# A change to a kernel

A Trainium2 kernel in Tile. Each change is traced through the code before it is run; then its result is given, and at the end why.

## The inputs

From the reference program:

~~~python
D_MODEL = 1024
BATCH = 1
SEQ = 1024
DEPTH = 1
GRID_W = 64
HEAD_DIM = 64
D_MIX = D_MODEL
C_WIDTH = D_MIX // 4
A_WIDTH = ((D_MIX - C_WIDTH) // 2 // HEAD_DIM) * HEAD_DIM
B_WIDTH = D_MIX - C_WIDTH - A_WIDTH
A_HEADS = A_WIDTH // HEAD_DIM
B_HEADS = B_WIDTH // HEAD_DIM
NA_KH = 8
NA_KW = 16
POOL_WINDOWS = (2, 4, 8, 16)
N_POOL_GROUPS = 4
POOL_CH = C_WIDTH // N_POOL_GROUPS
R_W = 32
R_A = 32
R_G = 64
DECAY_SCALE = math.exp(-0.5)
GN_EPS = 64e-5
IN_WIDTH = 3 * A_WIDTH + 3 * B_WIDTH + R_W + R_A + R_G + C_WIDTH
N_GROUPS = 4
EXPERTS_PER_GROUP = 8
N_EXPERTS = N_GROUPS * EXPERTS_PER_GROUP
TOP_K = 2
D_EXPERT = 512
MOE_BLOCK = 128
ALPHA = (2 * DEPTH) ** 0.25
BETA = (8 * DEPTH) ** -0.25
LN_EPS = 1e-5
NEG_INF = -1e30
kernel_name = "hybrid_natten_rwkv7_pool_hmoe_encoder"
~~~

The reference program's inputs, by name, type and shape:

~~~text
x: float32 [1, 1024, 1024]
c: float32 [1, 1024]
w_mod: float32 [1, 1024, 6144]
b_mod: float32 [1, 6144]
w_in: float32 [1, 1024, 2688]
na_rpb: float32 [1, 6, 15, 31]
rw_conv: float32 [1, 3, 1152]
rw_w0: float32 [1, 2, 384]
rw_w_up: float32 [1, 2, 32, 384]
rw_a0: float32 [1, 2, 384]
rw_a_up: float32 [1, 2, 32, 384]
rw_g_up: float32 [1, 64, 384]
rw_k_k: float32 [1, 384]
rw_k_a: float32 [1, 384]
rw_r_k: float32 [1, 6, 64]
rw_gn_gain: float32 [1, 384]
rw_gn_bias: float32 [1, 384]
pool_w: float32 [1, 4, 64, 64]
pool_scale: float32 [1, 256]
w_out: float32 [1, 1024, 1024]
ln1_gain: float32 [1, 1024]
ln1_bias: float32 [1, 1024]
ln2_gain: float32 [1, 1024]
ln2_bias: float32 [1, 1024]
moe_w_group: float32 [1, 1024, 4]
moe_b_group: float32 [1, 4]
moe_w_expert: float32 [1, 1024, 32]
moe_b_expert: float32 [1, 32]
moe_w_gate: float32 [1, 32, 1024, 512]
moe_w_up: float32 [1, 32, 1024, 512]
moe_w_down: float32 [1, 32, 512, 1024]
~~~

## The kernel

This version passes the check below. Parts that the changes do not touch are left out, as marked.

~~~python
import itertools
import math
from contextlib import ExitStack, nullcontext
import numpy as np
import concourse.bass as bass
import concourse.tile as tile
from concourse import mybir
F32 = mybir.dt.float32
F32R = mybir.dt.float32r
I32 = mybir.dt.int32
AF = mybir.ActivationFunctionType
OP = mybir.AluOpType
AX = mybir.AxisListType
PSUM = bass.MemoryType.PSUM
DRAM = bass.MemoryType.DRAM
D = 1024
S = 1024
NH = 384
# ... lines 19 to 21 left out
ALPHA = 2.0 ** 0.25
LN_EPS = 1e-5
GN_EPS = 64e-5
NB, NPRE, NX, NY, NP = 3, 3, 4, 3, 50
NEG = -1e30
_CONST_COLS = {}
def _consts():
    blocks = []
    pos = 0
    def add(name, a):
        nonlocal pos
        a = np.asarray(a, np.float32)
        assert a.shape[0] == 128
        _CONST_COLS[name] = (pos, a.shape[1])
        blocks.append(a)
        pos += a.shape[1]
# ... lines 38 to 68 left out
    cs = np.clip(q - 8, 0, 48)
    add("colmask", np.where((kc >= cs) & (kc < cs + 16), 0.0, NEG))
    t = np.arange(S)
    ed = np.zeros((128, 2, 16), np.float32)
    iv = np.zeros((128, 2), np.float32)
    for g, win in enumerate((2, 4, 8, 16)):
        lo = np.clip(t - win // 2, 0, S - 1)
        hi = np.clip(t + win // 2 - 1, 0, S - 1)
        rc = (1.0 / (hi - lo + 1)).astype(np.float32)
        rows = slice(64 * (g % 2), 64 * (g % 2) + 64)
        ed[rows, g // 2, :8] = rc[:8]
        ed[rows, g // 2, 8:] = rc[-8:]
        iv[rows, g // 2] = 1.0 / win
    add("pedge", ed.reshape(128, 32))
    add("pinv", iv)
    add("iota128", np.broadcast_to(np.arange(128), (128, 128)))
# ... lines 85 to 91 stand in the diff
    add("m3", np.broadcast_to((128 * np.arange(8)[:, None] + np.array([0, 32, 64])).reshape(1, 24), (128, 24)))
    add("before", np.broadcast_to(2 * np.arange(1, 16) + (3 - NPRE), (128, 15)))
    return np.ascontiguousarray(np.concatenate(blocks, axis=1))
XTB, WAT, WMB, UB, WB = 2, (3, 5, 7), 3, 2, 3
NPE, UACT, AHEAD = 2, 1, 2
_CONSTS = _consts()
_NCOL = _CONSTS.shape[1]
# ... lines 99 to 105 stand in the diff
F0, FS, SOLVE, INV, OUT = 17, ((1,), (1,), (1, 0)), 2, 13, 1
W0 = 3
class Builder:
    def __init__(self, nc, I, out):
        self.nc, self.I, self.out = nc, I, out
    def setup(self):
        nc, tc, I = self.nc, self.tc, self.I
        self.cp = self.ctx.enter_context(tc.tile_pool(name="cp", bufs=1))
        self.dram = self.ctx.enter_context(tc.tile_pool(name="dram", bufs=1, space=DRAM))
        cst = self.cst
        nc.sync.dma_start(cst[:, 0:256], I["consts"][:, 0:256])
        self.C = {k: cst[:, a:a + n] for k, (a, n) in _CONST_COLS.items()}
        self.C["iota32"] = self.C["iota128"][:, 0:32]
        eps = self.cp.tile([128, 4], F32, name="eps")
        nc.vector.memset(eps[:, 0:1], LN_EPS)
        nc.vector.memset(eps[:, 1:2], GN_EPS)
        nc.vector.memset(eps[:, 2:3], 0.0)
        self.eps = eps
    def columns(self):
        nc, I = self.nc, self.I
# ... lines 126 to 144 left out
        self.fc = self.cp.tile([128, 2, 3, 16], F32, name="fc")
    def split(self, pool, src, shape, tag, bufs, eng=None):
# ... lines 147 to 170 left out
    def mod_acc(self, pool, c0, n, acc, bufs, eng=None):
        nc, I = self.nc, self.I
# ... lines 173 to 180 left out
    def phase1(self):
        nc, tc, I, C = self.nc, self.tc, self.I, self.C
        ident = C["ident"]
        dt = lambda n, *s: self.dram.tile(list(s), F32, name=n)
        hd = self.hd = dt("hd", 18, 128, S)
        self.wd = dt("wd", 2, 3, 128, 2, 1040)
        self.zrd, self.bkd = dt("zrd", 3, 2, 128, 2048), dt("bkd", 3, 2, 128, 2048)
        self.vtd, self.bgd = dt("vtd", 3, 64, 16, 128), dt("bgd", 3, 128, 2, S)
        pool = lambda n, bufs=1, **k: tc.tile_pool(name=n, bufs=bufs, reuse_waits="tile", **k)
        with ExitStack() as ctx:
# ... lines 191 to 197 left out
            with pool("xs", 2, side="right") as xs:
# ... lines 199 to 204 left out
                bc = xs.tile([128, 2, 8], F32, name="bc", bufs=1)
# ... lines 206 to 227 left out
                pgs = [[ps.tile([128, 512], F32, name="pg", bufs=4) for _ in range(2)] for _ in range(2)]
                pgs.append([ps.tile([128, 512], F32, name="pt", bufs=3) for _ in range(2)])
                m1 = xs.tile([128, 2, 8], F32, name="m1", bufs=1)
                after = got.ins
                def modulate(k):
                    wm = xs.tile([128, 2, 8, 128], F32, name="wm", bufs=WMB)
                    acc = xs.tile([128, 2, 128], F32, name="acc")
# ... lines 235 to 251 left out
                    for i in range(2):
                        x, sh, sc = xnT[i][:, k, :], m1[:, 0, k:k + 1], m1[:, 1, k:k + 1]
# ... lines 254 to 283 left out
            def gemm(c0, evac):
                wh, wl = self.load_w(wp, c0)
                for nh in range(2):
                    pg = ps.tile([128, 512], F32, name="pg", bufs=4)
# ... lines 288 to 290 left out
            def heads(first, hp, part=(1, 0, 2)):
                for i in part:
                    h = st.tile([128, S], F32, name="h")
                    gemm(NH * (first + i) + 128 * hp,
                         lambda nh, ns, pg: nc.scalar.activation(h[:, ns], pg, AF.Copy,
                                                                 scale=0.125 if first + i == 0 else 1.0))
                    nc.sync.dma_start(hd[3 * (first + i) + hp], h)
            with pool("lb", side="right") as lb:
# ... lines 299 to 301 left out
                def done(n, evac, also=None):
# ... lines 303 to 329 left out
    def layer_norm(self, pool, src, dst, act=False):
# ... lines 331 to 343 left out
    def norm_rows(self, pool, src, sums, junk, dst, gain, bias, alone, out_sum):
        nc, n = self.nc, -1.0 / D
        mv = pool.tile([128, 4], F32, name="mv", bufs=6)
        if sums.shape[1] == 2:
            nc.vector.tensor_scalar(mv[:, 0:1], sums[:, 0:1], sums[:, 1:2], n, op0=OP.add, op1=OP.mult)
        else:
            nc.vector.tensor_scalar(mv[:, 0:1], sums, n, None, op0=OP.mult)
        nc.scalar.activation(junk, src, AF.Square, bias=mv[:, 0:1], accum_out=mv[:, 1:2])
        nc.scalar.activation(mv[:, 2:3], mv[:, 1:2], AF.Sqrt, bias=self.eps[:, 0:1], scale=1.0 / D)
        nc.vector.reciprocal(mv[:, 3:4], mv[:, 2:3])
        if alone:
            for h in range(2):
                c = slice(512 * h, 512 * h + 512)
                nc.vector.scalar_tensor_tensor(dst[:, c], src[:, c], mv[:, 0:1], gain[:, c], op0=OP.add, op1=OP.mult)
                nc.vector.scalar_tensor_tensor(dst[:, c], dst[:, c], mv[:, 3:4], bias[:, c], op0=OP.mult, op1=OP.add,
                                               accum_out=out_sum[:, h:h + 1] if out_sum is not None else None)
            return
        nc.vector.tensor_mul(mv[:, 1:2], mv[:, 0:1], mv[:, 3:4])
        nc.scalar.activation(dst, src, AF.Identity, bias=mv[:, 1:2], scale=mv[:, 3:4])
        nc.gpsimd.tensor_mul(dst, dst, gain)
        if out_sum is None:
            nc.vector.tensor_add(dst, dst, bias)
        else:
            nc.vector.scalar_tensor_tensor(dst, dst, 1.0, bias, op0=OP.mult, op1=OP.add, accum_out=out_sum)
    def mod_rest(self, mr, ps):
        nc, C = self.nc, self.C
        for i in range(4):
            for q in range(4):
                c0 = 2048 + 1024 * i + 256 * q
                acc = mr.tile([128, 256], F32, name="acc2")
# ... lines 374 to 383 left out
        nc, C = self.nc, self.C
# ... lines 385 to 409 left out
        for nh in range(2):
# ... lines 411 to 418 left out
        nc, I = self.nc, self.I
# ... lines 420 to 429 left out
        R = slice
# ... lines 431 to 434 left out
    def low_rank(self, lb, nh, pg):
        nc, ns, al = self.nc, slice(512 * nh, 512 * nh + 512), slice(32, 64)
# ... lines 437 to 445 left out
        nc.scalar.activation(t, pg, AF.Tanh, scale=0.5)
# ... lines 447 to 451 left out
    def lora(self, ps, lb):
        nc, C = self.nc, self.C
        for d in range(2):
            sig = lb.tile([128, 8, NH], F32, name="sig")
            for tt in range(8):
                pg = ps.tile([128, NH], F32, name="pg", bufs=4)
# ... lines 458 to 481 left out
    def natten_bias(self):
        nc, tc, I = self.nc, self.tc, self.I
        self.rpbd = self.dram.tile([90, 64, 128], F32, name="rpbd")
        with tc.tile_pool(name="rp", bufs=1) as rp:
# ... lines 486 to 490 left out
    def natten(self, hp, at, ps):
        nc, tc, C = self.nc, self.tc, self.C
        bank = self.bank
        bias = at.tile([128, 15, 64], F32, name="bias")
# ... lines 495 to 508 left out
                nc.tensor.transpose(pt[:, 128 * j:128 * j + 128], vT[:, 128 * c:128 * c + 128], C["ident"])
# ... lines 510 to 546 left out
                        nc.tensor.transpose(pt[:, 128 * j:128 * j + 128], p[:, 128 * (g + j):128 * (g + j) + 128], C["ident"])
# ... lines 548 to 569 left out
        nc, C = self.nc, self.C
# ... lines 571 to 584 left out
        nc.scalar.activation(sq, k, AF.Square, scale=self.kk_c[:, hp:hp + 1])
# ... lines 586 to 597 left out
        for nh in range(2):
# ... lines 599 to 612 left out
                nc.tensor.transpose(pv[:, 128 * j:128 * j + 128], v[:, 128 * tt:128 * tt + 128], C["ident"])
# ... lines 614 to 646 left out
        for nh in range(2):
# ... lines 648 to 661 left out
        nc, C = self.nc, self.C
# ... lines 663 to 684 left out
    def rwkv_solve(self, am, rp, first=False):
        nc, C = self.nc, self.C
# ... lines 687 to 701 left out
        T = rp.tile([128, 32, 32], F32, name="T")
# ... lines 703 to 717 left out
    def rwkv_inverse(self, am, t, rp, tp, ps):
        nc, C = self.nc, self.C
# ... lines 720 to 722 left out
        tt = tp.tile([128, 16, 2, 64], F32, name="tt", bufs=2)
# ... lines 724 to 737 left out
        for g in range(4):
            lo, y1 = self.lo, self.y1
# ... lines 740 to 743 left out
            py = ps.tile([128, 4, 64], F32, name="g")
# ... lines 745 to 758 left out
    def rwkv_scan(self, hp, am, tt, rp, ps, after, yp=None):
        nc, C = self.nc, self.C
# ... lines 761 to 777 left out
                    nc.tensor.transpose(pk[:, j], bk[:, j], C["ident"])
# ... lines 779 to 782 left out
        def direction(d):
# ... lines 784 to 814 left out
            for step in range(16):
# ... lines 816 to 819 left out
                fc = self.fc[:, d, hp, 4 * g + j:4 * g + j + 1]
# ... lines 821 to 869 left out
    def rwkv_out(self, hp, y, rp, ps, to=None):
        nc, C = self.nc, self.C
# ... lines 872 to 887 left out
        for nh in range(2):
            ns = slice(512 * nh, 512 * nh + 512)
# ... lines 890 to 895 left out
                self.gate = nc.tensor.transpose(pt[:, j], y[:, 4 * nh + j], C["ident"]).ins
# ... lines 897 to 904 left out
    def phase3_weights(self, p3, wp, mk):
        nc, I = self.nc, self.I
# ... lines 907 to 912 left out
        self.rows = p3.tile([128, 3, D], F32, name="rows")
# ... lines 914 to 922 left out
    def phase3(self, p3, wo, mk, ps):
        nc, tc, I, C = self.nc, self.tc, self.I, self.C
        rows = self.rows
        with ExitStack() as ctx:
            def first(x, **k):
                p = ctx.enter_context(tc.tile_pool(name=f"w{x}", bufs=1, reuse_waits="tile", **k))
# ... lines 929 to 933 left out
            wk = ctx.enter_context(tc.tile_pool(name="wk", bufs=2, reuse_waits="tile"))
# ... lines 935 to 937 left out
            def load(tt):
                ts = slice(128 * tt, 128 * tt + 128)
# ... lines 940 to 949 left out
            def project(tt):
# ... lines 951 to 961 left out
                sm = wk.tile([128, 4], F32, name="sm", bufs=4)
                for nh in range(2):
                    ns = slice(512 * nh, 512 * nh + 512)
                    pg = ps.tile([128, 512], F32, name="pg")
# ... lines 966 to 970 left out
                    nc.vector.scalar_tensor_tensor(t[:, ns], t[:, ns], ALPHA, pg, op0=OP.mult, op1=OP.add,
                                                   accum_out=sm[:, nh:nh + 1])
# ... lines 973 to 976 left out
            def norms(tt, x1, sm, cum):
                ts = slice(128 * tt, 128 * tt + 128)
# ... lines 979 to 989 left out
                        nc.tensor.transpose(pt[:, j], u[:, 128 * k:128 * k + 128], C["ident"])
                    nc.scalar.copy(uT[kh], pt)
                pl = ps.tile([128, 36], F32, name="pg" if tt >= PLG else "pl")
# ... lines 993 to 995 left out
            done = []
# ... lines 997 to 1006 left out
    def expert_parts(self, x, w, parts):
        for i in parts:
            src = self.I[("moe_w_gate", "moe_w_up", "moe_w_down")[i]][0, x]
            yield w[i], src.rearrange("(p k) n -> p k n", k=8) if i < 2 else src.rearrange("(j p) n -> p j n", p=128)
    def expert_load(self, x, w, parts):
        for dst, src in self.expert_parts(x, w, parts):
            self.nc.sync.dma_start(dst, src)
    def route_tile(self, tt, pl, cum, wk, ps):
        nc, C = self.nc, self.C
        V = nc.vector
        ix, pos, mx, ge = (self.rs[n] for n in ("ix", "pos", "mx", "ge"))
# ... lines 1018 to 1020 left out
        def first_max(src, n, m, i):
# ... lines 1022 to 1024 left out
            V.tensor_tensor_reduce(out=c, in0=c, in1=iota[:, 0:n], scale=1.0, scalar=1e30, op0=OP.add, op1=OP.min,
                                   accum_out=i)
# ... lines 1027 to 1030 left out
        pen = tile(4, "pen")
# ... lines 1032 to 1058 left out
        for j in range(2):
            c = tile(32, "c32")
            V.tensor_tensor_reduce(out=c, in0=pc[:, 0:32], in1=oh[j], scale=1.0, scalar=0.0, op0=OP.mult, op1=OP.add,
                                   accum_out=pos[:, j, tt:tt + 1])
# ... lines 1063 to 1070 left out
    def router(self, tc):
        nc, I = self.nc, self.I
        self.rtc = tc
        with ExitStack() as ctx:
            p = ctx.enter_context(tc.tile_pool(name="rt", bufs=1))
            ps = ctx.enter_context(tc.tile_pool(name="psr", bufs=2, space=PSUM))
            self.expert_load(2, (self.wg[2], self.wu[2], self.wd[2]), range(3))
            self.route(p, ps)
    def route(self, p, ps):
        nc, C = self.nc, self.C
        n = [0]
        def T(*shape, dt=F32):
            n[0] += 1
            return p.tile([128, *shape], dt, name=f"rt{n[0]}")
        V = nc.vector
        S1 = V.tensor_single_scalar
        bc = lambda a, m: a[:, :, None].to_broadcast([128, a.shape[1], m])
# ... lines 1088 to 1093 stand in the diff
        nbi = T(33, dt=I32)
        V.tensor_copy(nbi, cnt)
        S1(nbi, nbi, 127, op=OP.add)
        S1(nbi, nbi, 7, op=OP.arith_shift_right)
        nA, nV, hot, nB, key = T(33), T(33), T(33), T(33), T(33)
        V.tensor_copy(nA, nbi)
        V.tensor_scalar(hot, cnt, 128.0, None, op0=OP.is_gt)
        V.scalar_tensor_tensor(nA, C["kbase"], 0.0, nA, op0=OP.is_ge, op1=OP.add)
        V.scalar_tensor_tensor(nA, nA, 1.0, hot, op0=OP.subtract, op1=OP.mult)
        V.tensor_sub(nV, nA, hot)
        V.scalar_tensor_tensor(key, cnt, -32.0, C["kbase"], op0=OP.mult, op1=OP.add)
        V.scalar_tensor_tensor(nB, cnt, 0.0, hot, op0=OP.is_gt, op1=OP.subtract)
        V.scalar_tensor_tensor(nB, C["kbase"], NPRE - 0.5, nB, op0=OP.is_gt, op1=OP.mult)
        tot = T(2)
# ... lines 1108 to 1114 left out
        V.tensor_reduce(col(3), w[E], axis=AX.X, op=OP.add)
        V.tensor_scalar(col(5), col(3), 2.0, float(3 - NPRE) + 4096.0, op0=OP.mult, op1=OP.add)
        V.scalar_tensor_tensor(col(5), hot[E, 32:33], -4096.0, col(5), op0=OP.mult, op1=OP.add)
        oh = T(32)
        V.tensor_scalar(oh[E], C["ident"][E, 0:32], col(5), None, op0=OP.mult)
        pz = ps.tile([128, 512], F32, name="pg", bufs=4)
        nc.tensor.matmul(pz[0:32, 96:128], C["ones"][E, 0:32], oh[E], start=True, stop=True)
        di, dj = T(16, dt=I32), T(16, dt=I32)
        row, un = T(16), T(16)
        V.tensor_copy(di, fl(self.rs["pos"]))
        S1(dj, di, 127, op=OP.bitwise_and)
        V.tensor_copy(row, dj)
        ohr, ohs = T(16, 128), T(16, 128, dt=F32R)
        for j in range(16):
            last = nc.gpsimd.tensor_scalar(ohr[:, j], C["iota128"], row[:, j:j + 1], None, op0=OP.is_equal)
            nc.scalar.activation(ohs[:, j], ohr[:, j], AF.Copy, scale=C["orow1"][:, j:j + 1])
        S1(di, di, 7, op=OP.arith_shift_right)
        V.tensor_copy(un, di)
# ... lines 1133 to 1140 stand in the diff
        V.tensor_reduce(col(1), w[E], axis=AX.X, op=OP.add)
        V.tensor_scalar(w[E, 0:15], C["before"][E], col(1), None, op0=OP.is_le)
        V.tensor_reduce(col(2), w[E, 0:15], axis=AX.X, op=OP.add)
        V.scalar_tensor_tensor(col(2), col(2), tot[E, 0:1], col(1), op0=OP.min, op1=OP.add)
        V.tensor_scalar(w[E], pz[E, 96:128], col(1), None, op0=OP.is_le)
        V.tensor_reduce(col(1), w[E], axis=AX.X, op=OP.add)
        V.scalar_tensor_tensor(col(2), col(1), float(NPRE), col(2), op0=OP.add, op1=OP.add)
        V.scalar_tensor_tensor(col(2), col(2), ec(3), ec(2), op0=OP.mult, op1=OP.add)
        V.scalar_tensor_tensor(q[E, 6:7], col(0), 1.0, ec(4), op0=OP.add, op1=OP.subtract)
        V.scalar_tensor_tensor(q[E, 7:8], col(3), 1.0, ec(4), op0=OP.add, op1=OP.subtract)
# ... lines 1151 to 1153 left out
        V.scalar_tensor_tensor(col(4), col(7), 64.0, col(6), op0=OP.mult, op1=OP.add)
        oh = T(32)
        V.tensor_scalar(oh[E], C["ident"][E, 0:32], col(4), None, op0=OP.mult)
        nc.tensor.matmul(pz[:, 64:96], C["ones"][E], oh[E], start=True, stop=True)
        pos, m8 = T(8), T(8)
# ... lines 1159 to 1164 stand in the diff
        pa, mm = T(16), T(16)
        V.tensor_reduce(pa, ohe, axis=AX.X, op=OP.add)
        V.tensor_copy(di, pa)
        S1(dj, di, 63, op=OP.bitwise_and)
        V.tensor_copy(pa, dj)
        S1(di, di, 6, op=OP.arith_shift_right)
# ... lines 1171 to 1175 left out
        blk = T(16, NP, dt=F32R)
        V.tensor_tensor(blk, bc(pa, NP), C["iota128"][:, None, 0:NP].to_broadcast([128, 16, NP]), op=OP.is_equal)
        pi = ps.tile([128, 512], F32, name="pg", bufs=4)
        for j in range(16):
            nc.tensor.matmul(pi[:, 0:NP], ohs[:, j], blk[:, j], start=j == 0, stop=j == 15)
# ... lines 1181 to 1183 left out
        V.tensor_scalar(ex[E], ty[E], 1.0, None, op0=OP.min)
        V.scalar_tensor_tensor(ty[E], ex[E], ec(1), ty[E], op0=OP.mult, op1=OP.add)
        ohp, ohn = T(8, NP), T(NP)
        V.tensor_tensor(ohp[E], C["iota128"][E, None, 0:NP].to_broadcast([32, 8, NP]),
                        pos[E, :, None].to_broadcast([32, 8, NP]), op=OP.is_equal)
        V.tensor_tensor(ohp[E], ohp[E], ty[E, :, None].to_broadcast([32, 8, NP]), op=OP.mult)
        V.tensor_reduce(ohn[E], ohp[E].rearrange("p a b -> p b a"), axis=AX.X, op=OP.add)
        nc.tensor.matmul(pz[0:1, 0:NP], C["ones"][E, 0:1], ohn[E], start=True, stop=True)
        cd = self.code
        cs, ce, cl = cd[0:1, 0:NP], cd[0:1, NP:2 * NP], cd[0:1, 2 * NP:3 * NP]
        V.tensor_copy(cl, pz[0:1, 0:NP])
        V.tensor_tensor(cl[:, 0:NPRE], cl[:, 0:NPRE], low, op=OP.max)
        S1(cs, cl, 3, op=OP.bitwise_and)
        S1(ce, cl, 2, op=OP.arith_shift_right)
        S1(cl, cs, 1, op=OP.min)
# ... lines 1199 to 1225 stand in the diff
        self.setup()
        self.mixd = self.dram.tile([7, 128, S], F32, name="mixd")
        self.phase1()
        pool = lambda n, **k: tc.tile_pool(name=n, bufs=1, reuse_waits="tile", **k)
        with pool("ps2", space=PSUM) as ps0:
            with ExitStack() as left:
                rp = left.enter_context(pool("rw"))
                class ps:
                    tile = staticmethod(lambda shape, dt, name: ps0.tile(shape, dt, name=name, bufs=2))
                with pool("ri", side="right") as ri, pool("at", side="right") as at:
                    self.lo = ri.tile([128, 4, 128], F32, name="lo")
                    self.y1 = ri.tile([128, 4, 128], F32, name="y1")
                    self.sn = [[rp.tile([128, 128], F32, name=f"sn{d}{i}") for i in range(2)] for d in range(2)]
                    for t in [self.lo, self.y1] + self.sn[0] + self.sn[1]:
# ... lines 1240 to 1251 left out
                mk = wo.enter_context(tc.tile_pool(name="mk", bufs=2, reuse_waits="tile", side="right"))
# ... lines 1253 to 1255 left out
                gates = self.gates[-G_STEPS - 1:-1], self.gates[-1], self.gate
# ... lines 1257 to 1262 left out
    def plan(self, am, ri, rp, ps, bank, fill):
# ... lines 1264 to 1270 left out
        tt = self.rwkv_inverse(am[0], t, ri, rp, ps)
# ... lines 1272 to 1301 left out
        self.gates.append(self.gate)
        self.y = y
    def experts(self):
        nc, I = self.nc, self.I
        ctx = ExitStack()
# ... lines 1307 to 1315 stand in the diff
        hT = sb("m_hT", [128, 512])
        pgu = [pt(f"m_pgu{i}") for i in range(2)]
        pT = [pt(f"m_pT{i}") for i in range(2)]
# ... lines 1319 to 1325 stand in the diff
            sems[n] = ctx.enter_context(nc.semaphore("m_" + n))
        sem = sems.__getitem__
        W = [I["moe_w_gate"][0], I["moe_w_up"][0], I["moe_w_down"][0]]
        SIZES = ((3, 128), (2, 64), (1, 32))
        SURE = S * 2 // 128
        def size(e, g):
            return e.snap(e.value_load(code[0:1, g:g + 1], min_val=0, max_val=3))
# ... lines 1333 to 1344 left out
        def go_on(e, g, new, end, step):
            if g + 1 < SURE:
                step(g + 1)
            elif g + 1 == NP:
                end()
            else:
                with e.If(new == 0):
                    end()
                with e.If(new > 0):
                    step(g + 1)
        def pipeline(e, rows, head, down, turn):
# ... lines 1356 to 1366 left out
            by_size(e, c, lambda t: rows(0, t))
            step(0, None, c)
        def wait(e, name, v):
            if v:
                e.wait_ge(sem(name), v)
        with nc.Block() as blk:
            @blk.sync
            def _(e):
                sent = []
                def load(dst, src, name, n, on=None):
                    if len(sent) >= 2:
                        e.wait_ge(*sent[-2])
                    e.dma_start(dst, src, cond=on).then_inc(sem(name), 16)
                    sent.append((sem(name), 16 * n))
                def finish(g):
# ... lines 1382 to 1394 stand in the diff
                    if g < NPRE:
                        for x in "GUD":
                            e.sem_inc(sem(f"{x}{b}"), 16)
                    else:
                        on = e.snap(e.value_load(code[0:1, 2 * NP + g:2 * NP + g + 1], min_val=0, max_val=1)) > 0
                        ev = e.snap(e.value_load(code[0:1, NP + g:NP + g + 1], min_val=0, max_val=31))
                        gu = lambda w: w[bass.ds(ev, 1)].rearrange("o (p k) n -> p (o k) n", k=8)
                        wait(e, "gu1", max(g - NB + 1, 0))
                        load(wg[b], gu(W[0]), f"G{b}", n, on)
                        load(wu[b], gu(W[1]), f"U{b}", n, on)
                        wait(e, "y1", max(g - NB + 1, 0))
                        load(wd[b], W[2][bass.ds(ev, 1)].rearrange("o (j p) n -> p (o j) n", p=128), f"D{b}", n, on)
# ... lines 1407 to 1413 stand in the diff
                c = []
                def gather(g, c):
                    by_size(e, c, lambda t: e.indirect_dma_start(
                        out=xg[0:t, g % NX], out_offset=None, in_=self.u2d, in_offset=off(idx[0:t, g:g + 1]),
                        bounds_check=S - 1, oob_is_err=False).then_inc(sem(f"xg{g % NX}"), 16))
# ... lines 1419 to 1428 stand in the diff
                def step(g, c):
                    rows_out(g, c[0])
                    if g + NX < NP:
                        c = c + [size(e, g + NX)]
                        def refill():
# ... lines 1434 to 1445 stand in the diff
                def rows(g, t):
                    e.wait_ge(sem(f"xg{g % NX}"), 16 * (g // NX + 1))
                    for hf in range(2):
                        for j in range(4):
                            k = 4 * hf + j
                            i = e.transpose(pT[hf][:, t * j:t * j + t], xg[0:t, g % NX, k:D:8], ident[0:t, 0:t])
                        i.then_inc(sem(f"T{hf}"), 1)
                def parts(b, t):
                    return (((0, wu[b], 0), (64, wg[b], 0)) if t == 64 else
                            ((0, wu[b], 0), (32, wu[b], 256), (64, wg[b], 0), (96, wg[b], 256)))
                def head(g, t):
                    b, n = g % NB, g // NB + 1
                    e.wait_ge(sem("xT"), 2 * g + 2)
# ... lines 1459 to 1467 left out
                    else:
                        n = 8 * t
                        e.sem_inc(sem("gu0"), 1)
# ... lines 1471 to 1473 left out
                        i.then_inc(sem("gu1"), 1)
                def turn(g, t):
# ... lines 1476 to 1479 left out
                    i.then_inc(sem("ht"), 1)
                def down(g, t):
                    b = g % NB
                    e.wait_ge(sem("hs"), g + 1)
                    wait(e, "e0", g)
                    wait(e, "e1", g)
                    e.wait_ge(sem(f"D{b}"), 16 * (g // NB + 1))
                    if t == 128:
                        for f in range(4):
                            for nh in range(2):
                                i = mm(py[nh], hT[:, 128 * f:128 * f + 128], wd[b][:, f, 512 * nh:512 * nh + 512],
                                       start=f == 0, stop=f == 3)
                                if f == 3:
                                    i.then_inc(sem(f"y{nh}"), 1)
                    else:
                        n = 8 * t
                        for a in range(64 // t):
                            for j in range(n // 128):
                                f = a * n // 128 + j
                                for o in range(0, 128, t):
                                    c = o // t * n
                                    i = mm(py[0][o:o + t, 0:n], hT[:, 64 * j + t * a:64 * j + t * a + t],
                                           wd[b][:, f, c:c + n], start=f == 0, stop=f == 3)
                                    if f == 3 and o in (64 - t, 128 - t):
                                        i.then_inc(sem(f"y{o // 64}"), 1)
                pipeline(e, rows, head, down, turn)
            def evac_T(e, g, t, hf):
                e.wait_ge(sem(f"T{hf}"), g + 1)
                (e.tensor_copy if hf else e.copy)(
                    xT[:, 4 * hf:4 * hf + 4, 0:t],
                    pT[hf][:, 0:4 * t].rearrange("p (k t) -> p k t", k=4)).then_inc(sem("xT"), 1)
            def out(e, g, t, q):
# ... lines 1512 to 1524 stand in the diff
                def head(g, t):
                    if t == 128:
                        for q in range(2):
                            e.wait_ge(sem(f"gu{q}"), g + 1)
                            e.activation(sil[:, 256 * q:256 * q + 256], pgu[q][:, 0:256], AF.Silu).then_inc(sem("sil"), 1)
                    else:
                        e.wait_ge(sem("gu1"), g + 1)
                        e.activation(sil[0:64, 0:8 * t], pgu[0][64:128, 0:8 * t], AF.Silu).then_inc(sem("sil"), 2)
                def turn(g, t):
# ... lines 1534 to 1541 stand in the diff
                    wait(e, "ht", g)
                    if t == 128:
                        for q in range(2):
                            e.wait_ge(sem("sil"), 2 * g + 1 + q)
                            c = slice(256 * q, 256 * q + 256)
                            e.tensor_mul(h[:, c], sil[:, c], pgu[q][:, 256:512]).then_inc(sem("h"), 1)
                    else:
                        n = 8 * t
# ... lines 1550 to 1592 stand in the diff
        "moe_b_expert", "moe_w_gate", "moe_w_up", "moe_w_down"]
def build(nc, I, out):
    dram = lambda n, shape, dt=F32: nc.dram_tensor(n, shape, dt, kind="Internal").ap()
# ... lines 1596 to 1610 stand in the diff
    with ExitStack() as ctx:
        sb = lambda n, shape: ctx.enter_context(nc.sbuf_tensor(n, shape, F32)).ap()
        at = lambda t: nc.lookup_mloc(t.tensor).addr
        sbr = lambda n, shape: ctx.enter_context(nc.sbuf_tensor(n, shape, F32, side="right")).ap()
        w0, w1 = b.placed
        mark = sb("mark", [128, 8])
        sb("gap", [128, (at(w0) - at(mark)) // 4 - 8])
        assert at(sb("hold0", [128, 12288])) == at(w0)
        mark = sbr("markr", [128, 8])
        n = (at(mark) - at(w1)) // 4 - 12288
        assert n >= NX * D
        b.xg = sbr("m_xg", [128, NX, D])
        sbr("gapr", [128, n - NX * D])
        assert at(sbr("hold1", [128, 12288])) == at(w1)
        b.wg, b.wu, b.wd = zip(*[b.expert_views(w[:, 0:12288].rearrange("p (i n) -> p i n", i=3))
                                 for w in (w0, w1, sb("w2", [128, 12288]))])
        with tile.TileContext(nc, schedule_with_timeline_sim=True) as tc:
# ... lines 1628 to 1635 stand in the diff
    import concourse.bacc as bacc
    from concourse.bass_utils import run_bass_kernel_spmd
    nc = bacc.Bacc("TRN2", target_bir_lowering=False, num_devices=1)
    arrays, I = {}, {}
    for name in _INS + ["consts"]:
        a = _CONSTS if name == "consts" else np.ascontiguousarray(inputs[name])
        arrays[f"in_{name}_dram"] = a
        I[name] = nc.dram_tensor(f"in_{name}_dram", a.shape, mybir.dt.from_np(a.dtype), kind="ExternalInput").ap()
    out = nc.dram_tensor("out_0_dram", (1, S, D), F32, kind="ExternalOutput").ap()
# ... lines 1645 to 1647 left out
~~~

## The check

Each version is built for the chip and then run in the instruction-level simulator with its race detector on. The run must end, and the outputs must be finite and agree with the reference within bounds. A version can fail by a data race, a semaphore race, a deadlock, NaN or inf, wrong values, a read of memory that it has not written, or a refusal by the build. The simulator fills memory that was never written with NaN and refuses most reads of bytes that still belong to an earlier tile. Tile gives a tile its slot at its first write; tiles of one tag take their slots in the order in which the code first writes them, while other ready work may be reordered; a deadlock over slots is found when the kernel is built.

## Change 1, to the kernel above

~~~diff
--- before.py
+++ after.py
@@ -85,7 +85,7 @@
     add("stri", p[:, None] < p[None, :])
     add("tok1", p[:, None] + 1)
     add("orow1", 2 * (p[:, None] + 128 * (np.arange(16) % 8)[None, :]) + np.arange(16)[None, :] // 8 + 1)
-    add("pen", np.where(p[:, None] == 0, [[1.0, 2 * S + 1]], 4096.0))
+    add("pen", np.where(p[:, None] == 0, [[1.0]], 4096.0))
     e33 = np.concatenate([np.broadcast_to(np.arange(32), (128, 32)), p[:, None]], axis=1)
     add("kbase", e33 - 1e6 * (e33 == 0))
     add("ecol", np.stack([p, 4 * p, np.where(p < NPRE, p, 0), p >= NPRE, p == 0], axis=1))
@@ -99,7 +99,7 @@
 NSV = 3
 BEGIN = 14
 MB, LA = 2, 2
-NL, FAL, DGV = 2, 7, 2
+LONE = 6
 ALONE, BEHIND, PLG = 6, 1, 6
 WOE = (0,) * 8
 G_STEPS, G_PER, G_LAST = 6, 1, 8
@@ -1088,6 +1088,7 @@
         fl = lambda a: a.rearrange("p a b -> p (a b)")
         cnt = self.rs["cnt"]
         E = slice(0, 32)
+        V.memset(self.leps, LN_EPS / ALPHA ** 2)
         low = p.tile([1, NPRE], I32, name="low")
         for x in range(NPRE):
             nc.gpsimd.memset(low[:, x:x + 1], 4 * x + 1)
@@ -1133,8 +1134,15 @@
         ohe = T(16, 32)
         V.tensor_tensor(ohe, C["iota32"][:, None, :].to_broadcast([128, 16, 32]), bc(fl(self.rs["ix"]), 32),
                         op=OP.is_equal)
+        ge, mx = self.rs["ge"], self.rs["mx"]
+        pg, d, gates = T(8), T(8), T(2, 8)
+        nc.scalar.activation(ge, ge, AF.Exp)
         with self.rtc.issue_after(last.ins):
+            nc.gpsimd.tensor_sub(d, mx[:, 1], mx[:, 0])
+            nc.gpsimd.tensor_add(ge[:, :, 0:2], ge[:, :, 0:2], ge[:, :, 2:4])
+            nc.gpsimd.tensor_add(pg[:, :, None], ge[:, :, 0:1], ge[:, :, 1:2])
             nc.gpsimd.memset(self.xg, 0.0)
+        nc.scalar.activation(d, d, AF.Exp)
         V.scalar_tensor_tensor(w[E], key[E, 0:32], key[E, 32:33], nA[E, 0:32], op0=OP.is_lt, op1=OP.mult)
         V.tensor_reduce(col(0), w[E], axis=AX.X, op=OP.add)
         V.scalar_tensor_tensor(w[E], C["iota32"][E], ec(0), nB[E, 0:32], op0=OP.is_lt, op1=OP.mult)
@@ -1159,6 +1167,10 @@
         V.tensor_scalar(pos[E], C["iota32"][E, 0:8], col(6), None, op0=OP.add)
         V.tensor_scalar(m8[E], C["iota32"][E, 0:8], col(7), 2.0, op0=OP.add, op1=OP.mult)
         V.scalar_tensor_tensor(pos[E], m8[E], tot[E, 1:2], pos[E], op0=OP.min, op1=OP.add)
+        V.scalar_tensor_tensor(pg, d, 1.0, pg, op0=OP.add, op1=OP.mult)
+        V.tensor_scalar(pg, pg, ALPHA, None, op0=OP.mult)
+        V.reciprocal(gates[:, 0], pg)
+        V.tensor_mul(gates[:, 1], gates[:, 0], d)
         base = T(32)
         V.tensor_copy(base, pz[:, 64:96])
         V.tensor_mul(ohe, ohe, base[:, None, :].to_broadcast([128, 16, 32]))
@@ -1199,27 +1211,17 @@
         new = p.tile([1, NP], I32, name="new")
         V.tensor_tensor(new[:, 0:NP - NB], ce[:, NB:NP], ce[:, 0:NP - NB], op=OP.not_equal)
         V.tensor_tensor(cl[:, NB:NP], cl[:, NB:NP], new[:, 0:NP - NB], op=OP.mult)
-        emp, gat, trash = T(NP), T(NP), T(NP)
-        nc.gpsimd.tensor_scalar(trash, C["iota128"][:, 0:NP], C["pen"][:, 1:2], None, op0=OP.add)
+        emp, gat = T(NP), T(NP)
         ii = self.idx
         V.tensor_scalar(emp, pi[:, 0:NP], 0.0, C["pen"][:, 0:1], op0=OP.is_equal, op1=OP.mult)
         V.scalar_tensor_tensor(gat, pi[:, 0:NP], -1.0, emp, op0=OP.add, op1=OP.add)
-        V.tensor_copy(ii[:, NP:2 * NP], gat)
-        S1(ii[:, 0:NP], ii[:, NP:2 * NP], 1, op=OP.arith_shift_right)
-        V.scalar_tensor_tensor(emp, pi[:, 0:NP], 0.0, trash, op0=OP.is_equal, op1=OP.mult)
-        V.scalar_tensor_tensor(gat, pi[:, 0:NP], -1.0, emp, op0=OP.add, op1=OP.add)
-        V.tensor_copy(ii[:, NP:2 * NP], gat)
-        ge, mx = self.rs["ge"], self.rs["mx"]
-        nc.scalar.activation(ge, ge, AF.Exp)
-        pg, d, gates = T(8), T(8), T(2, 8)
-        nc.gpsimd.tensor_add(ge[:, :, 0:2], ge[:, :, 0:2], ge[:, :, 2:4])
-        nc.gpsimd.tensor_add(pg[:, :, None], ge[:, :, 0:1], ge[:, :, 1:2])
-        nc.gpsimd.tensor_sub(d, mx[:, 1], mx[:, 0])
-        nc.scalar.activation(d, d, AF.Exp)
-        V.scalar_tensor_tensor(pg, d, 1.0, pg, op0=OP.add, op1=OP.mult)
-        V.reciprocal(gates[:, 0], pg)
-        V.tensor_mul(gates[:, 1], gates[:, 0], d)
-        nc.sync.dma_start(self.gate_d, fl(gates))
+        V.tensor_copy(ii, gat)
+        S1(ii, ii, 1, op=OP.arith_shift_right)
+        blg = T(16, NP)
+        nc.gpsimd.tensor_tensor(blg, blk.bitcast(F32), bc(fl(gates), NP), op=OP.mult)
+        for j in range(16):
+            nc.tensor.matmul(pi[:, 64:64 + NP], ohr[:, j], blg[:, j], start=j == 0, stop=j == 15)
+        nc.scalar.copy(self.gs, pi[:, 64:64 + NP])
     def mixer(self, ctx, tc):
         nc = self.nc
         self.ctx, self.tc = ctx, tc
@@ -1307,9 +1309,12 @@
         sb = lambda n, shape, dt=F32: ctx.enter_context(nc.sbuf_tensor(n, shape, dt)).ap()
         pt = lambda n: ctx.enter_context(nc.psum_tensor(n, [128, 512], F32)).ap()
         wg, wu, wd = self.wg, self.wu, self.wd
-        self.x1_late = [w.rearrange("p (t k) n -> p t (k n)", k=2) for w in wu[1:]]
-        idx, code, ident, xg = self.idx, self.code, self.C["ident"], self.xg
+        idx, code, ident, xg, gs = self.idx, self.code, self.C["ident"], self.xg, self.gs
         y = sb("m_y", [128, NY, D])
+        g2 = sb("m_g2", [128, D])
+        ls = sb("m_ls", [128, 8, 16])
+        gain, bias = self.late[:, 0], self.late[:, 1]
+        acc = [w[:, 2 * i:2 * i + 2].rearrange("p k n -> p (k n)") for w in (wg[0], wu[0]) for i in range(4)]
         xT = sb("m_xT", [128, 8, 128])
         sil = sb("m_sil", [128, 512])
         h = sb("m_h", [128, 512])
@@ -1319,7 +1324,8 @@
         ph = pt("m_ph")
         py = [pt(f"m_py{i}") for i in range(2)]
         sems = {}
-        names = ["T0", "T1", "xT", "gu0", "gu1", "sil", "h", "ht", "hs", "y0", "y1", "e0", "e1", "late"]
+        names = ["T0", "T1", "xT", "gu0", "gu1", "sil", "h", "ht", "hs", "y0", "y1", "e0", "e1", "late", "g2", "done", "o"]
+        names += [f"l{i}" for i in range(8)] + [f"f{x}" for x in ("stat", "sd", "rs", "n", "g", "a")]
         names += [f"{w}{b}" for w in "GUD" for b in range(NB)]
         names += [f"xg{b}" for b in range(NX)] + [f"sc{b}" for b in range(NY)]
         for n in names:
@@ -1382,13 +1388,8 @@
                     for x in sent[-3:]:
                         e.wait_ge(*x)
                     wait(e, "T1", g + 1)
-                    late = [self.rows_d[3]] + [I[n][0:1, :].to_broadcast([128, D]) for n in ("ln2_gain", "ln2_bias")]
-                    for i, src in enumerate(late + [self.x1d[0:128, :]]):
-                        e.dma_start(self.late[:, i], src).then_inc(sem("late"), 16)
-                    wait(e, "gu1", g - (g - 1) % NB + 1)
-                    e.dma_start(self.x1_late[0][:, 0:NL], self.x1d[128:128 + 128 * NL, :].rearrange("(t p) d -> p t d", p=128)
-                                ).then_inc(sem("late"), 16)
-                    e.wait_ge(sem("late"), 80)
+                    for i, n in enumerate(("ln2_gain", "ln2_bias")):
+                        e.dma_start(self.late[:, i], I[n][0:1, :].to_broadcast([128, D])).then_inc(sem("late"), 16)
                 def step(g):
                     b, n = g % NB, g // NB + 1
                     new = size(e, g + 1) if SURE <= g + 1 < NP else None
@@ -1407,7 +1408,15 @@
                     m = len(sent)
                     go_on(e, g, new, lambda: finish(g), step)
                     del sent[m:]
+                e.dma_start(g2, self.rows_d[3]).then_inc(sem("g2"), 16)
                 step(0)
+                e.wait_ge(sem("done"), 1)
+                for tt in range(8):
+                    e.dma_start(acc[tt], self.x1d[128 * tt:128 * tt + 128, :]).then_inc(sem(f"l{tt}"), 16)
+                for tt in range(8):
+                    e.wait_ge(sem("fa"), tt + 1)
+                    e.dma_start(self.out[0, 128 * tt:128 * tt + 128, :], acc[tt]).then_inc(sem("o"), 16)
+                e.wait_ge(sem("o"), 128)
             @blk.gpsimd
             def _(e):
                 off = lambda a: bass.IndirectOffsetOnAxis(ap=a, axis=0)
@@ -1419,10 +1428,15 @@
                 def rows_out(g, c):
                     def send(t):
                         e.wait_ge(sem("e0"), g + 1)
+                        if g == 0:
+                            e.wait_ge(sem("g2"), 16)
+                        e.tensor_mul(y[0:t, g % NY, 0:512], y[0:t, g % NY, 0:512], g2[0:t, 0:512])
                         e.wait_ge(sem("e1"), g + 1)
+                        if g:
+                            landed(g - 1)
                         e.indirect_dma_start(
-                            out=self.ys_d, out_offset=off(idx[0:t, NP + g:NP + g + 1]), in_=y[0:t, g % NY], in_offset=None,
-                            bounds_check=2 * S + NPRE - 1, oob_is_err=False).then_inc(sem(f"sc{g % NY}"), 16)
+                            out=self.x1d, out_offset=off(idx[0:t, g:g + 1]), in_=y[0:t, g % NY], in_offset=None,
+                            bounds_check=S - 1, oob_is_err=False, compute_op=OP.add).then_inc(sem(f"sc{g % NY}"), 16)
                     by_size(e, c, send)
                 def landed(g):
                     wait(e, f"sc{g % NY}", 16 * (g // NY + 1))
@@ -1434,12 +1448,17 @@
                             wait(e, "T1", g + 1)
                             gather(g + NX, c[NX])
                         if_any(e, c[NX], g + NX, refill)
-                    go_on(e, g, c[1] if g + 1 < NP else None, lambda: [landed(k) for k in range(g - NY + 1, g + 1)],
+                    go_on(e, g, c[1] if g + 1 < NP else None, lambda: landed(g),
                           lambda k: step(k, c[1:]))
                 for g in range(NX):
                     c.append(size(e, g))
                     gather(g, c[g])
                 step(0, c)
+                e.sem_inc(sem("done"), 1)
+                e.wait_ge(sem("late"), 32)
+                for tt in range(LONE):
+                    e.wait_ge(sem("fn"), tt + 1)
+                    e.tensor_mul(acc[tt], acc[tt], gain).then_inc(sem("fg"), 1)
             @blk.tensor
             def _(e):
                 mm = e.matmul
@@ -1512,13 +1531,20 @@
                 e.wait_ge(sem(f"y{q}"), g + 1)
                 if g >= NY:
                     e.wait_ge(sem(f"sc{g % NY}"), 16 * (g // NY))
-                copy = e.tensor_copy if q else e.copy
+                def gated(p, r, n):
+                    c = slice(r, r + n)
+                    if q:
+                        return e.scalar_tensor_tensor(y[0:t, g % NY, c], p, gs[0:t, g:g + 1], g2[0:t, c],
+                                                      op0=OP.mult, op1=OP.mult)
+                    return e.activation(y[0:t, g % NY, c], p, AF.Copy, scale=gs[0:t, g:g + 1])
+                if q and g == 0:
+                    e.wait_ge(sem("g2"), 16)
                 if t == 128:
-                    i = copy(y[:, g % NY, 512 * q:512 * q + 512], py[q])
+                    i = gated(py[q], 512 * q, 512)
                 else:
                     n = 8 * t
                     for j in range(64 * q // t, 64 * (q + 1) // t):
-                        i = copy(y[0:t, g % NY, n * j:n * j + n], py[0][t * j:t * j + t, 0:n])
+                        i = gated(py[0][t * j:t * j + t, 0:n], n * j, n)
                 i.then_inc(sem(f"e{q}"), 1)
             @blk.scalar
             def _(e):
@@ -1534,8 +1560,17 @@
                     n = 512 if t == 128 else 4 * t
                     e.wait_ge(sem("ht"), g + 1)
                     e.copy(hT[:, 0:n], ph[:, 0:n]).then_inc(sem("hs"), 1)
+                def scale(tt):
+                    e.wait_ge(sem("frs"), tt + 1)
+                    e.activation(acc[tt], acc[tt], AF.Identity, bias=ls[:, tt, 13:14], scale=ls[:, tt, 15:16]
+                                 ).then_inc(sem("fn"), 1)
                 e.activation(sil[0:1, 0:1], ident[0:1, 0:1], AF.Silu)
                 pipeline(e, lambda g, t: evac_T(e, g, t, 0), head, lambda g, t: out(e, g, t, 0), turn)
+                for tt in range(8):
+                    e.wait_ge(sem("fstat"), tt + 1)
+                    e.activation(ls[:, tt, 14:15], ls[:, tt, 13:14], AF.Sqrt, bias=self.leps).then_inc(sem("fsd"), 1)
+                    if 0 < tt <= LONE:
+                        scale(tt - 1)
             @blk.vector
             def _(e):
                 def head(g, t):
@@ -1550,43 +1585,39 @@
                         e.wait_ge(sem("sil"), 2 * g + 2)
                         e.tensor_mul(h[0:64, 0:n], sil[0:64, 0:n], pgu[0][0:64, 0:n]).then_inc(sem("h"), 2)
                 pipeline(e, lambda g, t: evac_T(e, g, t, 1), head, lambda g, t: out(e, g, t, 1), None)
+                def stats(tt):
+                    e.wait_ge(sem(f"l{tt}"), 16)
+                    for h in range(2):
+                        e.bn_stats(ls[:, tt, 6 * h:6 * h + 6], acc[tt][:, 512 * h:512 * h + 512])
+                    e.bn_aggr(ls[:, tt, 12:14], ls[:, tt, 0:12].rearrange("p (a b) -> p a b", a=2)
+                              ).then_inc(sem("fstat"), 1)
+                def rstd(tt):
+                    e.wait_ge(sem("fsd"), tt + 1)
+                    i = e.reciprocal(ls[:, tt, 15:16], ls[:, tt, 14:15])
+                    if tt < LONE:
+                        i = e.scalar_tensor_tensor(ls[:, tt, 13:14], ls[:, tt, 12:13], -1.0, ls[:, tt, 15:16],
+                                                   op0=OP.mult, op1=OP.mult)
+                    i.then_inc(sem("frs"), 1)
+                def add(tt):
+                    if tt < LONE:
+                        e.wait_ge(sem("fg"), tt + 1)
+                        e.tensor_add(acc[tt], acc[tt], bias).then_inc(sem("fa"), 1)
+                        return
+                    e.scalar_tensor_tensor(acc[tt], acc[tt], ls[:, tt, 12:13], gain, op0=OP.subtract, op1=OP.mult)
+                    e.scalar_tensor_tensor(acc[tt], acc[tt], ls[:, tt, 15:16], bias, op0=OP.mult, op1=OP.add
+                                           ).then_inc(sem("fa"), 1)
+                for tt in range(8):
+                    if tt == 0:
+                        e.wait_ge(sem("late"), 32)
+                    stats(tt)
+                    if tt:
+                        rstd(tt - 1)
+                    if tt > 2:
+                        add(tt - 3)
+                rstd(7)
+                for tt in range(5, 8):
+                    add(tt)
         ctx.close()
-    def final(self, tc):
-        nc, I = self.nc, self.I
-        with ExitStack() as ctx:
-            cp = ctx.enter_context(tc.tile_pool(name="fc", bufs=1))
-            wk = ctx.enter_context(tc.tile_pool(name="fw", bufs=3))
-            ps = ctx.enter_context(tc.tile_pool(name="fp", bufs=6, space=PSUM))
-            self.eps = cp.tile([128, 1], F32, name="eps")
-            nc.vector.memset(self.eps, LN_EPS)
-            gt = cp.tile([128, 16], F32, name="gt")
-            nc.sync.dma_start(gt, self.gate_d)
-            dg = cp.tile([128, 16, 128], F32, name="dg")
-            for i in range(16):
-                i = 8 * (i % 2) + i // 2
-                (nc.vector if i % 8 < DGV else nc.gpsimd).tensor_scalar_mul(dg[:, i], self.C["ident"], gt[:, i:i + 1])
-            rows = self.late
-            yall = [w.rearrange("p (t j k) n -> p t j (k n)", t=2, j=2) for w in self.wg + self.wu[:1]]
-            fall = self.wd[0:2]
-            for tt in range(8):
-                ts = slice(128 * tt, 128 * tt + 128)
-                ys = yall[tt // 2][:, tt % 2]
-                nc.sync.dma_start(ys, self.ys_d[256 * tt:256 * tt + 256, :].rearrange("(t j) n -> t j n", j=2))
-                x = self.x1_late[(tt - 1) // 4][:, (tt - 1) % 4] if tt else rows[:, 3]
-                if tt > NL:
-                    nc.sync.dma_start(x, self.x1d[ts, :])
-                f, o = fall[tt // 4][:, tt % 4], ys[:, 0]
-                sm = wk.tile([128, 2], F32, name="sm")
-                for nh in range(2):
-                    ns = slice(512 * nh, 512 * nh + 512)
-                    pf = ps.tile([128, 512], F32, name="pf")
-                    for j in range(2):
-                        nc.tensor.matmul(pf, dg[:, tt + 8 * j], ys[:, j, ns], start=j == 0, stop=j == 1)
-                    nc.vector.tensor_mul(f[:, ns], pf, rows[:, 0, ns])
-                    nc.vector.scalar_tensor_tensor(f[:, ns], x[:, ns], ALPHA, f[:, ns], op0=OP.mult, op1=OP.add,
-                                                   accum_out=sm[:, nh:nh + 1])
-                self.norm_rows(wk, f, sm, ys[:, 1], o, rows[:, 1], rows[:, 2], tt >= FAL, None)
-                nc.sync.dma_start(self.out[0, ts, :], o)
 _INS = ["x", "c", "w_mod", "b_mod", "w_in", "na_rpb", "rw_conv", "rw_w0", "rw_w_up", "rw_a0", "rw_a_up", "rw_g_up",
         "rw_k_k", "rw_k_a", "rw_r_k", "rw_gn_gain", "rw_gn_bias", "pool_w", "pool_scale", "w_out",
         "ln1_gain", "ln1_bias", "ln2_gain", "ln2_bias", "moe_w_group", "moe_b_group", "moe_w_expert",
@@ -1596,15 +1627,15 @@
     b = Builder(nc, I, out)
     b.x1d = dram("x1_s", (S, D))
     b.u2d = dram("u2_s", (S, D))
-    b.ys_d = dram("ys_s", (2 * S + NPRE, D))
     b.rows_d = dram("rows_s", (4, 128, D))
-    b.gate_d = dram("gate_s", (128, 16))
     keep = ExitStack()
     b.cst = keep.enter_context(nc.sbuf_tensor("cst", [128, _NCOL], F32)).ap()
     rs = keep.enter_context(nc.sbuf_tensor("rs", [128, 113], F32)).ap()
     b.rs = {n: rs[:, 16 * i:16 * i + 16].rearrange("p (j t) -> p j t", j=2) for i, n in enumerate(("ix", "pos", "mx"))}
     b.rs.update(ge=rs[:, 48:80].rearrange("p (t g) -> p t g", g=4), cnt=rs[:, 80:113])
-    b.idx = keep.enter_context(nc.sbuf_tensor("m_idx", [128, 2 * NP], I32)).ap()
+    b.idx = keep.enter_context(nc.sbuf_tensor("m_idx", [128, NP], I32)).ap()
+    b.gs = keep.enter_context(nc.sbuf_tensor("m_gs", [128, NP], F32)).ap()
+    b.leps = keep.enter_context(nc.sbuf_tensor("m_le", [128, 1], F32)).ap()
     b.code = keep.enter_context(nc.sbuf_tensor("m_code", [1, 3 * NP], I32)).ap()
     with tile.TileContext(nc, schedule_with_timeline_sim=True) as tc, ExitStack() as ctx:
         b.mixer(ctx, tc)
@@ -1628,8 +1659,6 @@
             b.router(tc)
         b.late = b.xg
         b.experts()
-        with tile.TileContext(nc, schedule_with_timeline_sim=True) as tc:
-            b.final(tc)
     keep.close()
     return b
 def kernel(**inputs):
~~~

### Trace

1. Hunks in order.
- `pen` shrinks to one column; `NL, FAL, DGV` give way to `LONE = 6`.
- `route`: memset of new `leps`. The gate computation (`ge`, `d`, `pg`, `gates`) moves earlier and takes a factor 1/ALPHA.
- `route` tail: `idx` becomes [128, NP]. New `blg`, a second matmul group into `pi[:, 64:114]`, a copy to `gs`.
- `experts`: new `g2`, `ls`, `acc[0..7]` as views of `wg[0]` and `wu[0]`, new semaphores `g2, done, o, l0..l7, f*`.
- Sync: `finish` loads only gain and bias (`late` reaches 32). New `g2` load, `acc` loads after `done`, stores after `fa`.
- GpSimd `send`: an in-place `tensor_mul` on `y`, and the scatter becomes an accumulate into `x1d`. End of loop waits `landed(g)`, then `done`, then gain multiplies.
- `out`: gated evacuation. The scalar and vector tails do the final layer norm in raw Bass.
- `final` is removed, as are `ys_d` and `gate_d`. `gs` and `leps` are allocated.

2. Algebra. The old value was ALPHA·x1 + g2·Σ gate·y, normalised with eps. The new value is x1 + g2·Σ (gate/ALPHA)·y, with `LN_EPS / ALPHA ** 2`. Dividing the row by ALPHA divides the variance by ALPHA², so the normalised output is equal. `pg` is multiplied by ALPHA before `reciprocal`, and `gates[:, 1] = gates[:, 0] * d` inherits the factor.

3. `route`, under Tile. `pi[:, 0:50]` is the first group. The second group's `start=j == 0` clears the bank's written-bits but not its data. The first group has already finished in program order, so `emp` and `gat` still read valid data. Columns 64..113 are disjoint from 0..49, and Tile serializes same-bank accesses by two engines. `blg` runs on GpSimd with SBUF operands only. `ohr` and `blg` are both F32. Empty slots get `gs` = 0 because the matmul writes all 128 × 50 entries. `blk.bitcast(F32)` reads a float32r tile as float32; the Trainium skill does not say whether a compute read of that form is refused.

4. Indices. A filled slot holds `orow1` = 2·token + j + 1; minus 1 and shifted right by 1 gives the token, 0..1023. An empty slot on partition p > 0 gives (4096 − 1) >> 1 = 2047, above `bounds_check=S - 1`, so it is skipped. An empty slot on partition 0 gives (1 − 1) >> 1 = 0, so row 0 of `y` is added to token 0 with gate 0. `xg` was memset to 0 and gathers finite rows, so the addend is 0. A token appears at most once per expert block, and a block whose partition 0 is empty has no filled rows above it if positions fill from 0. Indices within one DMA are then unique.

5. Accumulate against accumulate on `x1d`. Trip g = 0 has no predecessor. Trip 1 waits `landed(0)`, which is `sc0 >= 16`. Trip 4 waits `landed(3)`, `sc0 >= 32`. The last trip ends in `landed(g)`. Each scatter waits for the previous one's full count, which is what the Trainium skill's "DMA: Bandwidth & Descriptors" asks of accumulating DMAs. By chaining, `done` follows all scatters, and the sync queue's reads of `x1d` follow `done`.

6. GpSimd `tensor_mul` followed by the scatter. The lines in `send`:
`e.tensor_mul(y[0:t, g % NY, 0:512], y[0:t, g % NY, 0:512], g2[0:t, 0:512])`, with no `.then_inc`;
`e.wait_ge(sem("e1"), g + 1)`;
`landed(g - 1)`;
`e.indirect_dma_start(... in_=y[0:t, g % NY] ...)`.
Does anything order the multiply's write of `y[:, 0, 0:512]` before the DMA's read at g = 0? `e1` is raised by the vector engine's `out`, which does not depend on the multiply. `landed(g - 1)` is skipped at g = 0 and afterwards concerns an earlier DMA. No drain stands between. The Trainium skill's "GPSIMD Engine Reference" states that consecutive Pool instructions are not a barrier between the Q7 cores: a core starts the next instruction while others may still be writing. A pair of cores generates the descriptors, and the SDMA engines then read partitions 0..t−1, written by up to eight cores. The write and the read are unordered on every trip, starting at g = 0.

7. Column split for small blocks: at t = 64, n = 512, q = 0 writes columns 0:512. At t = 32, n = 256, j = 0, 1 cover 0:512. The GpSimd multiply therefore applies `g2` to exactly the half that scalar wrote, after `e0`. Slot reuse of `y` waits `sc{g % NY}` in `out`, unchanged.

8. `acc` over `wg[0]`, `wu[0]`. Each `acc[i]` is 2 × 512 = 1024 floats. The loads follow `done`, which follows `e0` and `e1` of the last trip, which follow `y0`/`y1` of the last `down`. Matmuls complete in program order, so the last `head` that read buffer 0 is done. `finish` waits on the last three weight loads. `e.sem_inc(sem("done"), 1)` is a sequencer increment, but it stands behind the wait `landed(g)`, and what it certifies is DMA completion.

9. Vector tail, same engine. In `stats`, two `bn_stats` write `ls[:, tt, 0:12]` and `bn_aggr` reads them next with no semaphore. In `rstd`, `reciprocal` writes `ls[:, tt, 15:16]` and the next `scalar_tensor_tensor` reads it at once. In `add(6)` and `add(7)`, the second instruction reads `acc[tt]` that the first just wrote. The Trainium skill's "VectorE: DVE Perf Modes" warns that the pipeline drain does not make a same-engine read-after-write safe, with stale reads measured when no semaphore lies between consecutive ops. The removed `final` ran under Tile, which supplied those waits; this block is raw Bass. These are three further unordered pairs, met after the loop.

10. Tail semaphores. Vector order: stats0; stats1, rstd0; stats2, rstd1; stats3, rstd2, add0; and so on to stats7, rstd6, add4; then rstd7, add5..7. Scalar order: sqrt0; sqrt1, scale0; up to sqrt6, scale5; sqrt7. `scale(0)` needs `frs >= 1` from rstd0, which needs `fsd >= 1` from sqrt0. `add(0)` needs `fg >= 1`, which needs `fn >= 1` from scale0. `rstd(6)` needs sqrt6, issued after scale4, which needs rstd4, issued earlier. No cycle forms. Totals: `fstat`, `fsd`, `frs`, `fa` reach 8; `fn`, `fg` reach 6; `o` reaches 128; `late` is waited only at its full 32. Each has one incrementing engine. The overwrite of `ls[:, tt, 13:14]` follows `fsd`, after Sqrt has read it.

11. `late` aliases `xg` slots 0 and 1. Its loads follow `T1 >= g + 1`, and the transposes complete in order. SBUF grows by about 4.7 KiB per partition, and `idx` shrinks by 200 B. The lines needed for the total are left out.

12. Weighing. Values, indices and counts hold, and no deadlock appears. The first fault in time is the unsignalled GpSimd multiply on `y` against the scatter's read at g = 0, present on every schedule. The consecutive vector read-after-write pairs of step 9 follow later and are of the same kind. The forecast is a data race, reported first on `y[:, 0, 0:512]`.

Verdict before the run: it fails with a data race (chance of passing: 22 in 100).

### Result

The version failed with a data race.

~~~text
RaceCondition: Single-core race (core 0)
READ(m_y) without proper synchronization with prior op WRITE(m_y) which is Pool instruction #374, but this READ is only synchronized with Pool instructions through #369. The current op is SDMA packets on SWDGE queue 0 (qPoolDynamic) engines 0,1,2,3,4,5,6,7,8,9,10,11,12,13,14,15 (#26 on engine 0).
Prior Instruction I-13688 :  PL TensorTensor wait:S[m_g2]>=16 out=[dt.float32@m_y_set:[[3072, 32], [1, 512]]] in=[dt.float32@m_y_set:[[3072, 32], [1, 512]], dt.float32@m_g2_set:[[1024, 32], [1, 512]]] op=AluOpType.mult 
Current Instruction I-13692 :  PL DMACopy out=[dt.float32@x1_s_set:[[1024, 1024], [1, 1024]]] in=[dt.float32@m_y_set:[[3072, 32], [1, 1024]], dt.int32@m_idx_set:[[50, 32], [1, 1]], R[Pool_val_1023_13690]] queue=qPoolDynamic mode=Copy oob_is_err=False cce_op=AluOpType.add single_packet=False ant_dge_precooked=False  update:S[m_sc0]+=16
~~~

## Trying a fix

Step 6 found it: Pool #374 (I-13688) is the `tensor_mul` in `send`, and I-13692 is the t = 32 scatter, ordered only through Pool #369. The multiply needs a counted increment, waited for before the scatter. The vector-tail pairs of step 9 are mended likewise.

~~~diff
--- before.py
+++ after.py
@@ -1326,5 +1326,5 @@
         sems = {}
         names = ["T0", "T1", "xT", "gu0", "gu1", "sil", "h", "ht", "hs", "y0", "y1", "e0", "e1", "late", "g2", "done", "o"]
-        names += [f"l{i}" for i in range(8)] + [f"f{x}" for x in ("stat", "sd", "rs", "n", "g", "a")]
+        names += [f"l{i}" for i in range(8)] + [f"f{x}" for x in ("stat", "sd", "rs", "n", "g", "a", "b", "r", "x", "y")]
         names += [f"{w}{b}" for w in "GUD" for b in range(NB)]
         names += [f"xg{b}" for b in range(NX)] + [f"sc{b}" for b in range(NY)]
@@ -1431,8 +1431,10 @@
                         if g == 0:
                             e.wait_ge(sem("g2"), 16)
-                        e.tensor_mul(y[0:t, g % NY, 0:512], y[0:t, g % NY, 0:512], g2[0:t, 0:512])
+                        e.tensor_mul(y[0:t, g % NY, 0:512], y[0:t, g % NY, 0:512], g2[0:t, 0:512]
+                                     ).then_inc(sem("fy"), 1)
                         e.wait_ge(sem("e1"), g + 1)
                         if g:
                             landed(g - 1)
+                        e.wait_ge(sem("fy"), g + 1)
                         e.indirect_dma_start(
                             out=self.x1d, out_offset=off(idx[0:t, g:g + 1]), in_=y[0:t, g % NY], in_offset=None,
@@ -1589,5 +1591,6 @@
                     e.wait_ge(sem(f"l{tt}"), 16)
                     for h in range(2):
-                        e.bn_stats(ls[:, tt, 6 * h:6 * h + 6], acc[tt][:, 512 * h:512 * h + 512])
+                        e.bn_stats(ls[:, tt, 6 * h:6 * h + 6], acc[tt][:, 512 * h:512 * h + 512]).then_inc(sem("fb"), 1)
+                    e.wait_ge(sem("fb"), 2 * tt + 2)
                     e.bn_aggr(ls[:, tt, 12:14], ls[:, tt, 0:12].rearrange("p (a b) -> p a b", a=2)
                               ).then_inc(sem("fstat"), 1)
@@ -1596,4 +1599,6 @@
                     i = e.reciprocal(ls[:, tt, 15:16], ls[:, tt, 14:15])
                     if tt < LONE:
+                        i.then_inc(sem("fr"), 1)
+                        e.wait_ge(sem("fr"), tt + 1)
                         i = e.scalar_tensor_tensor(ls[:, tt, 13:14], ls[:, tt, 12:13], -1.0, ls[:, tt, 15:16],
                                                    op0=OP.mult, op1=OP.mult)
@@ -1604,5 +1609,8 @@
                         e.tensor_add(acc[tt], acc[tt], bias).then_inc(sem("fa"), 1)
                         return
-                    e.scalar_tensor_tensor(acc[tt], acc[tt], ls[:, tt, 12:13], gain, op0=OP.subtract, op1=OP.mult)
+                    e.wait_ge(sem("frs"), tt + 1)
+                    e.scalar_tensor_tensor(acc[tt], acc[tt], ls[:, tt, 12:13], gain, op0=OP.subtract, op1=OP.mult
+                                           ).then_inc(sem("fx"), 1)
+                    e.wait_ge(sem("fx"), tt - LONE + 1)
                     e.scalar_tensor_tensor(acc[tt], acc[tt], ls[:, tt, 15:16], bias, op0=OP.mult, op1=OP.add
                                            ).then_inc(sem("fa"), 1)
~~~

Each trip raises `fy` once and waits for g + 1 before its scatter, so all cores have written. In the tail `fb` reaches 16, `fr` 6 and `fx` 2; each of their waits follows its own increments, so no cycle forms. Four semaphores join 47 in the block. Slot reuse now also follows the multiply through `sc`. The remaining risk is a second fault in the accumulating scatter, the aliases of `wg[0]` or the values, none yet exercised to the end. Chance of passing: 77 in 100.

The patched version passed the check.

The pass confirms the `fy` order before the scatter, and with it values, space and accumulates run to the end; the patched version was not run on a chip. It cures the fault. The vector hunks (`fb`, `fr`, the `frs` wait, `fx`) were not tested alone, so whether the check would refuse their pairs stays unshown. That each trip calls `send` exactly once, as the `fy` count needs, rests on `by_size`, whose lines are left out; the pass bears it out for the inputs run. Given up are the overlap of each multiply with the issue of its own scatter and, in the tail, the overlap within each mended Vector pair.

## Why change 1 failed

The nearest rule is in the Trainium skill's "GPSIMD Engine Reference": a Pool instruction's completion gates what waits on its semaphore and does not hold back the next Pool instruction. By the printed message, queue order does not place the scatter's read after the multiply's write for the detector. Before the change GpSimd wrote nothing in `y`, and `e0` and `e1` covered both of its writers. Whether a chip would be exposed too is not shown (not run).

The trace in hindsight. The forecast was right, and step 6 decided it, down to trip g = 0. Step 11's "about 4.7 KiB" stands: `g2` 4096 B, `ls` 512 B, `gs` 200 B and `leps` 4 B sum to 4812 B. The first run started, so the build accepted `blk.bitcast(F32)` (step 3) and the space (step 11). Step 9 left out one pair, which the patched version closes with its `frs` wait: `rstd` writes `ls[:, tt, 15:16]`, and `add` reads it for tt of 6 and 7. Step 4 guessed that positions fill from 0, and steps 8 and 11 leaned on left-out lines.

To carry over. When raw Bass code puts a compute write before a DMA or an instruction on the same engine that reads it, check that something makes the reader follow the write's completion, such as a semaphore that the writer increments and the reader waits on. Queue order alone does not supply that for a DMA, for a Pool instruction that reads what another core wrote, or for consecutive Vector instructions.
